# A change to a kernel

A Trainium2 kernel in raw Bass. Each change is traced through the code before it is run; then its result is given, and at the end why.

## The inputs

From the reference program:

~~~python
D_MODEL = 1024
BATCH = 1
SEQ = 256
DEPTH = 2
GRID_W = 64
CTX_LEN = 256
HEAD_DIM = 64
N_MOD = 6
NORM_EPS = 1e-6
ROPE_BASE = 10000.0
BLOCK = 128
HY_GROUPS = 4
HY_WIDTH = HY_GROUPS * HEAD_DIM
HY_ORDER = 2
HY_BANDS = 16
HY_EMB_DIM = 1 + 2 * HY_BANDS
HY_FILTER_WIDTH = 64
HY_SHORT_CONV = 3
HY_DECAY_MIN = 3.07
HY_DECAY_MAX = 15.35
WA_Q_HEADS = 8
WA_KV_HEADS = 2
WA_GROUP = WA_Q_HEADS // WA_KV_HEADS
WINDOW = 128
DA_HEADS = 4
DA_QK_DIM = 32
DA_V_DIM = 2 * DA_QK_DIM
DA_LAMBDA_BASE = 0.8
DA_LAMBDA_AMP = 0.6
DA_LAMBDA_RATE = 0.3
HY_COLS = (HY_ORDER + 1) * HY_WIDTH
WA_Q_COLS = WA_Q_HEADS * HEAD_DIM
WA_KV_COLS = WA_KV_HEADS * HEAD_DIM
WA_COLS = WA_Q_COLS + 2 * WA_KV_COLS
DA_QK_COLS = DA_HEADS * 2 * DA_QK_DIM
DA_COLS = 2 * DA_QK_COLS + DA_HEADS * DA_V_DIM
IN_COLS = HY_COLS + WA_COLS + DA_COLS
MIX_WIDTH = HY_WIDTH + WA_Q_COLS + DA_HEADS * DA_V_DIM
PEER_HEADS = 8
N_KEYS = 128
N_EXPERTS = N_KEYS * N_KEYS
PEER_TOPK = 16
PEER_QDIM = 256
~~~

The reference program's inputs, by name, type and shape:

~~~text
x: float32 [1, 256, 1024]
c: float32 [1, 1024]
ctx: float32 [1, 256, 1024]
c_ctx: float32 [1024]
w_mod: float32 [2, 1024, 6144]
b_mod: float32 [2, 6144]
norm1_g: float32 [2, 1024]
w_in: float32 [2, 1024, 2304]
hy_conv_w: float32 [2, 3, 768]
hy_conv_b: float32 [2, 768]
hy_w1: float32 [2, 33, 64]
hy_b1: float32 [2, 64]
hy_freq: float32 [2, 64]
hy_w2: float32 [2, 64, 64]
hy_b2: float32 [2, 64]
hy_w3: float32 [2, 64, 1024]
hy_decay: float32 [2, 2, 2, 256]
hy_bias: float32 [2, 2, 256]
wa_sink: float32 [2, 8]
da_lq1: float32 [2, 32]
da_lk1: float32 [2, 32]
da_lq2: float32 [2, 32]
da_lk2: float32 [2, 32]
da_norm_g: float32 [2, 64]
w_out: float32 [2, 1024, 1024]
norm2_g: float32 [2, 1024]
peer_wq: float32 [2, 1024, 2048]
peer_keys: float32 [2, 8, 2, 128, 128]
peer_u: float32 [2, 16384, 1024]
peer_v: float32 [2, 16384, 1024]
final_g: float32 [1024]
~~~

## The kernel

This version passes the check below. Parts that the changes do not touch are left out, as marked.

~~~python
import math
from contextlib import ExitStack
import concourse.bass as bass
import numpy as np
from concourse import mybir
F32 = mybir.dt.float32
U32 = mybir.dt.uint32
ALU = mybir.AluOpType
ACT = mybir.ActivationFunctionType
AX = mybir.AxisListType.X
P = 128
D = 1024
KD = D // P
SEQ = 256
LAYERS = 2
GRID_W = 64
EPS = 1e-6
HYW = 256
HY_COLS = 3 * HYW
# ... lines 20 to 28 left out
HEADS = 8
TOPK = 16
# ... lines 31 to 37 left out
LAT, CTX = (0, 1), (2, 3)
# ... lines 39 to 41 left out
W_SLOTS, W_COLS = 3, 256
MOD_SLOTS = 4
U_ROWS, V_ROWS, DIAGS, BATCH = 6, 6, 4, 4
# ... lines 45 to 73 left out
def filter_units(l):
    return ([("f1", l)], [("f2", l)], [("f3", l, tt, o) for tt in range(2) for o in range(2)],
            [("sp", l, k) for k in range(5)])
def norm_units(l, ts):
    return [("n1", l, t) for t in ts] + [("n2", l, t) for t in ts] + [("n3", l, t) for t in ts] + \
        [("hT", l, ts, g) for g in range(2 * len(ts))]
def kv_units(l, ts):
    return [("K", l, ts, 0), ("V", l, ts, 0), ("K", l, ts, 1), ("K", l, ts, 2), ("V", l, ts, 1)]
def qkv_units(l, ts):
    out = []
    for u in [("Q", l, ts, 0), ("Q", l, ts, 1), ("Q", l, ts, 2), ("Q", l, ts, 3), ("K", l, ts, 0), ("V", l, ts, 0),
              ("Q", l, ts, 4), ("Q", l, ts, 5), ("K", l, ts, 1), ("K", l, ts, 2), ("V", l, ts, 1)]:
        out.append(u)
    if ts == LAT:
        turned, behind = [], []
        for u in out:
            turned.append(u)
            if u[0] in ("Q", "K"):
                behind.append(("r" + u[0],) + u[1:])
            if len(behind) > 2:
                turned.append(behind.pop(0))
        out = turned + behind
    return out
def hyena_units(l, ts):
    out = [("H", l, ts, b) for b in range(6)] + [("hb", l, ts, b) for b in range(6)]
    for o in range(2):
        out += [("fw", l, ts, o, m) for m in range(2)] + [("iv", l, ts, o)]
    return out
def attention_units(l, t):
    out = [("s", l, t, n) for n in range(AHEAD)]
    waiting = None
    for n in range(MAPS):
        if n + AHEAD < MAPS:
            out.append(("s", l, t, n + AHEAD))
        if n == WA_HEADS - 1:
            out.append(("sk", l, t))
        if n >= WA_HEADS and not has_pv(n):
            out.append(("cb", l, t, n + 1))
        if has_pv(n):
            out.append(("pt", l, t, n))
            if waiting is not None:
                out.append(("pv", l, t, waiting))
                if waiting == WA_HEADS - 1:
                    out.append(("tw", l, t))
            waiting = n
    return out + [("pv", l, t, waiting), ("t1", l, t), ("t2", l, t)]
def out_units(l, ts):
    out = []
    if len(ts) == 1:
        s = ts[0] // 2
        out += [("lb", l, ts, s, "gate1", 0), ("lb", l, ts, s, "a2", 1), ("lb", l, ts, s, "b2", 2)]
    else:
        out += [("lb", l, ts, 0, "gate1", 0), ("lb", l, ts, 1, "gate1", 1), ("lb", l, ts, 0, "a2", 2)]
    for t in ts:
        out += [("yT", l, ts, t, half) for half in range(2)]
    for n in range(4):
        out += [("wo", l, ts, n, t) for t in ts]
    if len(ts) == 2:
        out += [("lb", l, ts, 0, "b2", 0), ("lb", l, ts, 1, "a2", 1)]
    out += [("m1", l, t) for t in ts] + [("m2", l, t) for t in ts]
    for n, t in enumerate(ts):
        out.append(("m3", l, t))
        if len(ts) == 2 and n == 0:
            out.append(("lb", l, ts, 1, "b2", 2))
    return out + [("h2", l, ts, t, half) for t in ts for half in range(2)]
# ... lines 139 to 142 left out
def head_units(l, ts, h):
    return [("q", l, ts, h, 0), ("q", l, ts, h, 1), ("sc", l, ts, h)] + [("tk", l, t, h, p) for t in ts for p in range(6)]
COST = {"f1": 1, "f2": 1, "f3": 2, "sp": 2, "mk": 1, "mr": 1, "co": 1, "rr": 2, "rt": 1, "n1": 1, "n2": 1, "n3": 1.5,
        "hT": 1.2, "Q": 3.4, "K": 3.4, "V": 5, "H": 3.6, "rQ": 1.3, "rK": 1.3, "hb": 0.8, "fw": 2.6, "iv": 4.5,
        "s": 1.5, "sk": 0.3, "pt": 1.4, "pv": 1, "tw": 1.5, "t1": 2, "t2": 1.2, "lb": 0.1, "yT": 1.2, "wo": 3.4,
        "m1": 1, "m2": 1, "m3": 2.5, "h2": 1.2, "q": 2.5, "cb": 1, "sc": 1, "tk": 2}
def spread(units, first, last):
    total = sum(COST.get(u[0], 0.1) for u in units)
    done, out = 0.0, []
    for u in units:
        out.append((first + (last - first) * done / total, u))
        done += COST.get(u[0], 0.1)
    return out
def woven(*lists):
    return [u for _, u in sorted([x for n, units in enumerate(lists) for x in spread(units, 0.0, 1.0 + 1e-6 * n)],
                                 key=lambda x: x[0])]
# ... lines 159 to 176 stand in the diff
    l = QUEUE[q][0]
    out = []
    for h in range(1, HEADS):
        u = head_units(l, ts, h)
# ... lines 181 to 185 left out
def first_segment():
    T = TILE_ITEMS
    out = later_heads(0, (2,)) + later_heads(1, (0,)) + later_heads(2, (1, 3))
    hy, at, o, hd = hyena_units(0, LAT), attention_units(0, 0), out_units(0, (0,)), head_units(0, (0,), 0)
    out += timed(0, (norm_units(0, LAT)[6:], 0.5, 2.5), (qkv_units(0, LAT), 5, 28), (hy[0:6], 28, 40),
                 (hy[6:12], 40.5, 43), (hy[12:14], 45.2, 46.8), (hy[14:15], 49, 49), (hy[15:17], 51.5, 53),
                 (hy[17:18], 55.5, 55.5), (at[:-2], 57.5, 92), (at[-2:-1], 92.5, 92.5), (o[0:3], 95.1, 95.1),
# ... lines 193 to 195 left out
    a1, a3, o, hd = attention_units(0, 1), attention_units(0, 3), out_units(0, (1, 3)), head_units(0, (1, 3), 0)
# ... lines 197 to 202 left out
    n2, n0 = norm_units(1, (2,)), norm_units(1, LAT)
# ... lines 204 to 206 left out
    hy = hyena_units(1, LAT)
# ... lines 208 to 214 left out
def second_segment():
    T = TILE_ITEMS
    out = later_heads(4, (0,)) + later_heads(5, (1,))
    at, o, hd = attention_units(1, 1), out_units(1, (1,)), head_units(1, (1,), 0)
# ... lines 219 to 264 left out
TURNED = ordinals(lambda u: u[0] in ("rQ", "rK"))
# ... lines 266 to 277 left out
WINDOWED = ordinals(lambda u: u[0] == "f3")
# ... lines 279 to 297 left out
def build(nc, A, out):
    ctx = ExitStack()
    with ctx:
        def sb(name, shape, dt=F32):
            return ctx.enter_context(nc.sbuf_tensor("t_" + name, shape, dt))
        def sem(name):
            return ctx.enter_context(nc.semaphore(name))
        x_res = sb("x_res", [P, 4, D])
        area_y = sb("area_y", [P, 4, D])
        ring = sb("ring", [P, W_SLOTS * KD * W_COLS])
        rows = sb("rows", [P, (U_ROWS + V_ROWS) * D])
        hT = sb("hT", [P, KD, 256])
        h2T = sb("h2T", [P, KD, 256])
# ... lines 311 to 316 left out
        spec = sb("spec", [P, 5, 512])
        qpT = sb("qpT", [P, 512])
        sc_buf = sb("sc_buf", [P, 512])
        cands = sb("cands", [P, 512])
        idx = sb("idx", [P, 4, HEADS, TOPK], U32)
        gate = sb("gate", [P, 4, HEADS, TOPK])
# ... lines 323 to 355 left out
        rr = sb("rr", [P, 2])
# ... lines 357 to 378 left out
        bmod = rows[:, 8192:11264].rearrange("p (l r j) -> p l r j", l=LAYERS, r=3)
        mod_row = [rows[:, 11264 + n * 512:11776 + n * 512] for n in range(2)]
        qT_lat = qT[:, 0, :, :].rearrange("p b t -> p (b t)")
        g2_row = qT_lat[:, 0:1024].rearrange("p (l j) -> p l j", l=LAYERS)
# ... lines 383 to 387 left out
        w1_sb = keys_flat[0:EMB, 768:896].rearrange("p (l n) -> p l n", l=LAYERS)
        w2_sb = keys_flat[0:FW, 896:1024].rearrange("p (l n) -> p l n", l=LAYERS)
        f_z1 = [gate5[0:FW, 512 * l:512 * l + 256] for l in range(LAYERS)]
        f_z2 = [gate5[0:FW, 512 * l + 256:512 * l + 512] for l in range(LAYERS)]
        f_dec = [room_m[:, 0:1024], area_y[:, 1, :]]
        f_win = [area_y[:, 0, :], room_m[:, 1024:2048]]
# ... lines 394 to 401 stand in the diff
        rope_rep = area_y[:, 0, :].rearrange("p (a t c) -> p a t c", a=4, t=2)
        x_flat = x_res[:, 0:2, :].rearrange("p t n -> p (t n)")
        def hyena_room(ts):
            return x_flat if ts == CTX else room_m
        def conv_out(ts, b):
            return hyena_room(ts)[:, b * 256:(b + 1) * 256]
        def spectrum(ts, n):
            return hyena_room(ts)[:, n * 512:(n + 1) * 512].rearrange("p (m c) -> p m c", m=2)
        turn_in = [room_m[:, 1536 + n * 256:1792 + n * 256] for n in range(3)]
        turn_tmp = room_m[:, 2304:2560]
        p_buf = room_m[:, 0:2048].rearrange("p (n k) -> p n k", n=4)
# ... lines 413 to 420 stand in the diff
        mod_scr = nc.dram_tensor("mod_scr", (LAYERS, 2, 6 * D), F32, kind="Internal").ap()
        spec_scr = nc.dram_tensor("spec_scr", (P, 5, 512), F32, kind="Internal").ap()
# ... lines 423 to 425 left out
        first_in = sem("first_in")
        filter_in = sem("filter_in")
        x_in = sem("x_in")
# ... lines 429 to 433 left out
        bmod_in = sem("bmod_in")
        mod_used = sem("mod_used")
# ... lines 436 to 442 stand in the diff
        rope_rows = sem("rope_rows")
        keys_in = sem("keys_in")
# ... lines 445 to 455 left out
        win_arg = sem("win_arg")
        win_done = sem("win_done")
        fsum_ready = sem("fsum_ready")
# ... lines 459 to 494 left out
        def wait_group(eng, u):
            eng.wait_ge(pe_group, GROUP_AT[u] + 1)
        def wait_taken(eng, u):
            eng.wait_ge(freed_sem[emptied_by(u)], FREED_COUNT[u])
        def wait_some(eng, signal, count):
            if count > 0:
                eng.wait_ge(signal, count)
        def wait_room_m(eng, u):
            wait_some(eng, y_hy, count_before(HYENA, u))
            wait_some(eng, pv_done, count_before(PV, u))
            wait_some(eng, x_added, count_before(X_ADDED, u))
            wait_some(eng, h2_ready, count_before(MODULATED, u))
            wait_some(eng, mixed, count_before(MIXED, u))
# ... lines 508 to 513 stand in the diff
            return bank[GROUP_AT[u] % BANKS]
        def wslot(key):
            s = LOAD_AT[key] % W_SLOTS
# ... lines 517 to 531 left out
                for _, u in STAGES[2 + 2 * part]:
                    program_unit(u)
        first_list = [
# ... lines 535 to 544 stand in the diff
            (dag[:, :, :], A["da_norm_g"].unsqueeze(0).to_broadcast([P, LAYERS, 64])),
            (mask[:, 0, :], A["k_mask"][:, 0, P:2 * P]), (mask[:, 1, :], A["k_mask"][:, 1, 0:P]),
        ]
        for n, name in enumerate(("da_lq1", "da_lk1", "da_lq2", "da_lk2")):
            rest_list.append((lam_v[:, n, :], A[name].rearrange("l d -> (l d)").unsqueeze(0)
                              .to_broadcast([P, LAYERS * 32])))
        conv_list = []
        for l in range(LAYERS):
            for j in range(3):
                conv_list.append((conv_w[:, l, j, :], A["hy_conv_w"][l, j, :].rearrange("(b p) -> p b", p=P)))
            conv_list.append((conv_w[:, l, 3, :], A["hy_conv_b"][l, :].rearrange("(b p) -> p b", p=P)))
        bmod_list = []
        for l in range(LAYERS):
            for c in range(4):
                src = A["b_mod"][l].rearrange("(r c j) -> r c j", r=3, c=4)[:, c, :]
                bmod_list.append((bmod[32 * c:32 * c + 2, l, :, :], src.unsqueeze(0).to_broadcast([2, 3, 512])))
            for c in range(2):
                src = A["norm2_g"][l:l + 1, c * 512:(c + 1) * 512]
                bmod_list.append((g2_row[32 * c:32 * c + 2, l, :], src.to_broadcast([2, 512])))
        FIRST, FILTER, REST, BMOD = [16 * len(x) for x in (first_list, filter_list, rest_list + conv_list, bmod_list)]
        SCR_COL = {"gate1": 2, "b2": 3, "a2": 4, "gate5": 5}
        def scr_row(l, s, what):
            v = SCR_COL[what]
            return mod_scr[l, s:s + 1, v * D:(v + 1) * D].to_broadcast([P, D])
        block = ctx.enter_context(nc.Block())
        @block.sync
        def _(sp):
            def load_weights(n):
                kind, l, ts, c = LOADS[n]
                src = {"in": A["w_in"], "out": A["w_out"], "q": A["peer_wq"]}[kind]
                sp.dma_start(wslot(LOADS[n]), src[l].rearrange("(k p) c -> p k c", p=P)
# ... lines 576 to 585 stand in the diff
            for dst, src in rest_list:
                sp.dma_start(dst, src).then_inc(rest_in, 16)
# ... lines 588 to 596 stand in the diff
                    l, r = u[1], u[2]
                    sp.wait_ge(rows_ready, ROWS[u])
                    for c in range(4):
# ... lines 600 to 613 stand in the diff
                    for t in LAT:
                        sp.dma_start(x_res[:, t, :], A["x"][0, t * P:(t + 1) * P, :]).then_inc(lat_in, 16)
# ... lines 616 to 628 stand in the diff
                elif kind == "lb":
                    _, l, ts, s, what, row = u
                    wait_room_m(sp, u)
                    wait_spilled(sp, l)
                    sp.dma_start(m_row[row], scr_row(l, s, what)).then_inc(bc_in[row], 16)
                elif kind == "ldf":
                    wait_room_m(sp, u)
                    sp.dma_start(m_row[0], A["final_g"].unsqueeze(0).to_broadcast([P, D])).then_inc(fg_in, 16)
                elif kind == "z3":
                    t = u[2 - 1]
                    sp.wait_ge(out_ready, FINAL[u])
                    sp.dma_start(out[0, t * P:(t + 1) * P, :], area_y[:, t, :]).then_inc(out_sent, 16)
# ... lines 641 to 649 left out
        def _(pe):
# ... lines 651 to 662 left out
            def transposes(ps, blocks):
                for n, src in enumerate(blocks):
                    last = nc.tensor.transpose(ps[:, n * P:(n + 1) * P], src, ident[:, :])
# ... lines 666 to 671 left out
            def unit(u):
# ... lines 673 to 676 left out
                elif kind == "f2":
                    pe.wait_ge(sin_done, SINES["f1", u[1]])
                    ps = open_group(u)
                    close(nc.tensor.matmul(ps[0:FW, 0:256], w2_sb[:, u[1], :], f_z1[u[1]], start=True, stop=True))
                elif kind == "f3":
                    _, l, tt, o = u
# ... lines 683 to 685 left out
                    close(nc.tensor.matmul(ps[:, :], f_z2[l][:, tt * P:(tt + 1) * P], w3_sb[l][:, o * 512:(o + 1) * 512],
                                           start=True, stop=True))
                elif kind == "sp":
                    _, l, k = u
                    pe.wait_ge(fsum_ready, WINDOWED["f3", l, 1, 1])
                    ps = open_group(u)
# ... lines 692 to 698 stand in the diff
                    n, which = SLABS[u] - 1, 3 * l + r
                    if n == 0:
                        pe.wait_ge(c_ready, 1)
# ... lines 702 to 704 left out
                    for c in range(4):
                        last = nc.tensor.matmul(sum_bank[which % 2][32 * c:32 * c + 32, :], c_act[:, kk, :],
                                                mod_slab[n % MOD_SLOTS][:, c * 512:(c + 1) * 512],
                                                start=kk == 0, stop=kk == KD - 1)
                    last.then_inc(mod_used, 1)
                elif kind == "co":
# ... lines 711 to 718 left out
                elif kind == "hT":
                    _, l, ts, g = u
                    T = len(ts)
                    wait_some(pe, y_hy, count_before(HYENA, u))
                    pe.wait_ge(xn_ready, NORMED["n3", l, ts[-1]])
# ... lines 724 to 726 left out
                elif kind in ("Q", "K", "H"):
                    _, l, ts, b = u
                    T = len(ts)
# ... lines 730 to 733 left out
                    for kk in range(KD):
                        last = nc.tensor.matmul(ps[:, 0:T * P], w[:, kk, c:c + P], hT[:, kk, 0:T * P],
                                                start=kk == 0, stop=kk == KD - 1)
                    close(last)
                elif kind == "V":
# ... lines 739 to 743 left out
                    for n in range(len(ts)):
                        for kk in range(KD):
                            last = nc.tensor.matmul(ps[:, n * width:(n + 1) * width], hT[:, kk, n * P:(n + 1) * P],
# ... lines 747 to 756 left out
                elif kind == "hb":
# ... lines 758 to 760 left out
                    transposes(ps, [conv_out(ts, b)[:, tt * P:(tt + 1) * P] for tt in range(2)])
                elif kind == "fw":
                    _, l, ts, o, m = u
                    if o == 0:
                        wait_taken(pe, ("hb", l, ts, 5))
                    else:
                        pe.wait_ge(z_ready, Z_HALF["iv", l, ts, 0])
# ... lines 768 to 774 stand in the diff
                elif kind == "iv":
                    _, l, ts, o = u
                    pe.wait_ge(rest_in, REST)
                    pe.wait_ge(y_spec, Y_SPEC["fw", l, ts, o, 1])
                    ps = open_group(u)
                    for tt in range(2):
                        for m in range(2):
                            for n, mat in enumerate((dft_c, dft_i)):
                                last = nc.tensor.matmul(ps[:, tt * HYW:(tt + 1) * HYW], mat[:, m, tt * P:(tt + 1) * P],
                                                        spectrum(ts, n)[:, m, :], start=m == 0 and n == 0,
                                                        stop=m == 1 and n == 1)
                    close(last)
                elif kind == "s":
# ... lines 788 to 804 left out
                    last = nc.tensor.matmul(ps[:, 0:width], qT[part, t // 2, b, (t % 2) * P:(t % 2 + 1) * P],
                                            kT[part, kb, keys], start=True, stop=not masked)
                    if masked:
                        far = slice((1 - t) * P, (2 - t) * P)
                        last = nc.tensor.matmul(ps[:, far], ident[:, :], mask[:, t, :], start=False, stop=True)
# ... lines 810 to 818 left out
                elif kind == "pv":
# ... lines 820 to 829 left out
                    for k, c in enumerate(tiles):
                        last = nc.tensor.matmul(ob[:, h * 64:(h + 1) * 64], pT_buf[:, pt_slot(n) % 2, k * P:(k + 1) * P],
                                                v_sb[:, c, col:col + 64], start=k == 0, stop=k == len(tiles) - 1)
                    last.then_inc(pv_done, 1)
# ... lines 834 to 839 left out
                elif kind == "wo":
# ... lines 841 to 845 left out
                    for kk in range(KD):
                        last = nc.tensor.matmul(ps[:, 0:W_COLS], hT[:, kk, c:c + P], w[:, kk, :],
# ... lines 848 to 854 left out
                elif kind == "q":
                    _, l, ts, h, a = u
                    W = len(ts) * P
# ... lines 858 to 860 left out
                    for kk in range(KD):
                        last = nc.tensor.matmul(ps[:, 0:W], w[:, kk, a * P:(a + 1) * P], h2T[:, kk, 0:W],
                                                start=kk == 0, stop=kk == KD - 1)
                    close(last)
                elif kind == "sc":
                    _, l, ts, h = u
                    W = len(ts) * P
# ... lines 868 to 870 left out
                    for k in range(len(ts)):
                        for a in range(2):
                            last = nc.tensor.matmul(ps[:, (2 * k + a) * P:(2 * k + a + 1) * P],
# ... lines 874 to 876 left out
            def tick(i, lo, hi):
                n = i - MM_AT
                if lo <= n < hi:
                    q, k = n // TILE_ITEMS, n % TILE_ITEMS
                    if k == 0:
                        if q == 0:
                            pe.wait_ge(rows_ready, 3 * LAYERS)
# ... lines 884 to 887 left out
                    for r in range(2):
                        tok = slice(64 * r, 64 * r + 64)
                        for c in range(2):
                            last = nc.tensor.matmul(sum_bank[r][64 * c:64 * c + 64, :], diag[tok, n % DIAGS, :],
                                                    v_rows[n % V_ROWS][tok, c * 512:(c + 1) * 512],
                                                    start=k == 0, stop=k == TILE_ITEMS - 1)
                    last.then_inc(v_used, 1)
            pe.wait_ge(first_in, FIRST)
            through("pe", unit, tick)
        @block.scalar
        def _(act):
            def freed(ins):
                ins.then_inc(act_freed, 1)
            def unit(u):
                kind = u[0]
                if kind in ("f1", "f2"):
                    act.wait_ge(sin_arg, SINES[u])
# ... lines 905 to 921 stand in the diff
                                               at(u)[:, :].rearrange("p (a t) -> p a t", a=2), ACT.Copy))
                elif kind in ("n1", "m1", "z1"):
                    l, t = (LAYERS - 1, u[1]) if kind == "z1" else u[1:3]
# ... lines 925 to 930 left out
                    elif t in CTX:
                        act.wait_ge(x_in, 32)
                    else:
                        act.wait_ge(lat_in, 32)
                    nc.scalar.activation(area_y[:, t, :], x_res[:, t, :], ACT.Square, accum_out=ss[:, t:t + 1]) \
# ... lines 936 to 945 left out
                elif kind in ("Q", "K"):
                    _, l, ts, b = u
                    W = len(ts) * P
                    if ts == LAT:
# ... lines 950 to 953 left out
                        dst = turn_in[(TURNED[r] - 1) % 3]
                    elif kind == "Q":
                        dst = qT[:, 1, b, :]
                    else:
                        dst = kT[:, b, ts[0] * P:ts[0] * P + W]
                    wait_group(act, u)
                    freed(nc.scalar.activation(dst, at(u)[:, 0:W], ACT.Copy))
                elif kind == "V":
                    _, l, ts, j = u
                    width = P * (j + 1)
                    wait_group(act, u)
                    freed(nc.scalar.activation(v_sb[:, ts[0]:ts[-1] + 1, j * P:j * P + width],
# ... lines 966 to 974 stand in the diff
                    width = 512 if t < 2 else 256
                    if n == 0:
                        wait_room_m(act, u)
                        act.wait_ge(fsum_ready, 8)
# ... lines 979 to 985 left out
                    freed(nc.scalar.activation(p_buf[:, n % 4, 0:width], at(u)[:, 0:width], ACT.Exp,
                                               bias=nm[:, n:n + 1], scale=WA_SCALE if n < WA_HEADS else DA_SCALE,
                                               accum_out=lsum[:, n:n + 1]))
                elif kind == "lm":
# ... lines 990 to 1005 left out
                elif kind == "q":
                    _, l, ts, h, a = u
                    W = len(ts) * P
                    wait_group(act, u)
                    freed(nc.scalar.activation(qpT[:, a * W:(a + 1) * W], at(u)[:, 0:W], ACT.Copy))
                elif kind == "sc":
                    W = len(u[2]) * 2 * P
# ... lines 1013 to 1019 left out
            def tick(i, lo, hi):
# ... lines 1021 to 1026 left out
                if lo <= n < hi and n % TILE_ITEMS == TILE_ITEMS - 1:
# ... lines 1028 to 1030 left out
                    for r in range(2):
                        for c in range(2):
                            nc.scalar.activation(area_y[64 * r:64 * r + 64, t, c * 512:(c + 1) * 512],
                                                 sum_bank[r][64 * c:64 * c + 64, :], ACT.Copy).then_inc(acc_out, 1)
                n = i - DIAG_AT
                if lo <= n < hi:
# ... lines 1037 to 1039 left out
                    nc.scalar.activation(diag[:, n % DIAGS, :], ident2[:, :], ACT.Copy,
                                         scale=wgt[:, n // BATCH % 4, n % BATCH:n % BATCH + 1]).then_inc(diag_ready, 1)
            act.wait_ge(first_in, FIRST)
            nc.scalar.activation(c_tmp[:, :], c_raw[:, :], ACT.Exp, scale=-1.0).then_inc(c_exp, 1)
            through("act", unit, tick)
        @block.gpsimd
        def _(pool):
# ... lines 1047 to 1051 left out
            def power(dst, src, count, n):
                pool.wait_ge(ms_ready, n)
                nc.gpsimd.tensor_tensor(dst, src, mhalf[:, 0:count], ALU.pow).then_inc(rstd_ready, 1)
            def unit(u):
                kind = u[0]
                if kind == "mk":
                    n = SLABS[u] - 1
                    if n + MOD_SLOTS < len(slabs):
                        pool.wait_ge(mod_used, n + 1)
# ... lines 1061 to 1066 left out
            def tick(i, lo, hi):
                n = i
                if lo <= n < hi:
                    l, t = QUEUE[n // TILE_ITEMS]
                    h, j = n // TOPK % HEADS, n % TOPK
                    if n == 0:
                        pool.wait_ge(rows_ready, 3 * LAYERS)
                        wait_spilled(pool, LAYERS - 1)
                        wait_group(pool, ("co", 1))
# ... lines 1076 to 1080 left out
                    pool.indirect_dma_start(u_rows[n % U_ROWS], None, A["peer_u"],
# ... lines 1082 to 1084 left out
                if lo <= n < hi:
                    l, t = QUEUE[n // TILE_ITEMS]
                    h, j = n // TOPK % HEADS, n % TOPK
                    if n >= V_ROWS:
                        pool.wait_ge(v_used, n - V_ROWS + 1)
                    stand_alone(pool)
# ... lines 1091 to 1096 stand in the diff
            pool.wait_ge(pool_c, 1)
            through("pool", unit, tick)
        @block.vector
        def _(dve):
            V = nc.vector
            counts = {}
            def done(ins, signal=dve_c):
                counts[signal.name] = counts.get(signal.name, 0) + 1
                ins.then_inc(signal, 1)
                dve.wait_ge(signal, counts[signal.name])
            def freed(ins):
                done(ins, dve_freed)
            def top_k(u):
                _, l, t, h, part = u
                k = [ts for ts in ((2,), (0,), (1, 3), (1,)) if ("sc", l, ts, h) in POSITION and t in ts][0].index(t)
# ... lines 1112 to 1115 left out
                if part in (0, 1):
# ... lines 1117 to 1119 left out
                    if a == 0:
                        wait_taken(dve, ("sc", l, ts, h))
# ... lines 1122 to 1160 left out
                else:
# ... lines 1162 to 1166 left out
                    done(V.tensor_scalar(gate[:, t, h, :], ebest[:, :], rbest[:, 0:1], None, ALU.mult), top_ready)
            def unit(u):
                kind = u[0]
                if kind in ("f1", "f2"):
                    l, n = u[1], 0 if kind == "f1" else 1
                    wait_group(dve, u)
                    wait_some(dve, sin_done, SINES[u] - 1)
                    freed(V.tensor_scalar(f_arg, at(u)[0:FW, 0:256], fcol[:, l, 1 + n:2 + n], fcol[:, l, 0:1],
                                          ALU.add, ALU.mult))
                    done(V.tensor_scalar(f_rnd, f_arg, 1.0 / (2.0 * math.pi), ROUND, ALU.mult, ALU.add))
                    done(V.tensor_scalar(f_rnd, f_rnd, -ROUND, None, ALU.add))
                    done(V.scalar_tensor_tensor(f_arg, f_rnd, -C1, f_arg, ALU.mult, ALU.add))
                    done(V.scalar_tensor_tensor(f_arg, f_rnd, -C2, f_arg, ALU.mult, ALU.add))
# ... lines 1180 to 1194 stand in the diff
                    if n == 0:
                        dve.wait_ge(bmod_in, BMOD)
                    dve.wait_ge(mod_used, KD * (n + 1))
                    if n >= 2:
                        wait_some(dve, rows_out[n % 2], 64 * sum(1 for k in range(n % 2, n, 2) if k % 3 > 0))
                        if (n - 2) % 3 == 0:
                            wait_group(dve, ("co", (n - 2) // 3))
                    row = mod_row[n % 2]
                    ins = V.tensor_tensor(row, sum_bank[n % 2][:, :], bmod[:, l, r, :], ALU.add)
                    if r == 2:
                        done(ins)
                        ins = V.scalar_tensor_tensor(row[0:64, :], row[0:64, :], 1.0, g2_row[0:64, l, :],
                                                     ALU.add, ALU.mult)
                    done(ins, rows_ready)
                elif kind == "co":
# ... lines 1210 to 1215 left out
                    scale = modc[:, l, 2:4, :, :].rearrange("p c j s -> p (c j) s")
# ... lines 1217 to 1242 left out
                elif kind == "n3":
                    _, l, t = u
                    dve.wait_ge(rstd_ready, POWER["n2", l, t])
# ... lines 1246 to 1255 left out
                elif kind in ("rQ", "rK"):
                    _, l, ts, b = u
                    p = 0 if b < (4 if kind == "rQ" else 1) else 2
                    dst = qT[:, 0, b, :] if kind == "rQ" else kT[:, b, 0:256]
# ... lines 1260 to 1272 left out
                elif kind == "fw":
                    _, l, ts, o, m = u
                    re, im = at(u)[:, 0:HYW], at(u)[:, HYW:2 * HYW]
                    yre, yim, tmp = spectrum(ts, 0)[:, m, :], spectrum(ts, 1)[:, m, :], spectrum(ts, 3)[:, 0, :]
# ... lines 1277 to 1280 left out
                    h = [spec[:, k, o * HYW:(o + 1) * HYW] for k in (m, 2 + m, 4 if m == 0 else 1)]
                    wait_group(dve, u)
                    done(V.tensor_tensor(yre, re, h[0], ALU.mult))
                    done(V.tensor_tensor(tmp, im, h[1], ALU.mult))
                    done(V.tensor_tensor(yre, yre, tmp, ALU.subtract))
                    done(V.tensor_tensor(yim, re, h[1], ALU.mult))
                    freed(V.tensor_tensor(tmp, im, h[2], ALU.mult))
# ... lines 1288 to 1294 stand in the diff
                    dve.wait_ge(hyb_in, 16 * (l + 1))
# ... lines 1296 to 1302 stand in the diff
                    width = 512 if t < 2 else 256
                    wait_group(dve, u)
                    done(V.tensor_reduce(mx[:, n:n + 1], at(u)[:, 0:width], AX, ALU.max))
# ... lines 1306 to 1310 left out
                elif kind == "sk":
                    done(V.tensor_tensor(esink[:, :], nm[:, 0:WA_HEADS], sinks[:, u[1], :], ALU.add), sink_arg)
                elif kind == "cb":
# ... lines 1314 to 1316 left out
                    done(V.reciprocal(rr[:, 0:1], lsum[:, n:n + 1]))
# ... lines 1318 to 1390 left out
            def tick(i, lo, hi):
# ... lines 1392 to 1409 left out
                if lo <= n < hi and n % TILE_ITEMS == TILE_ITEMS - 1:
# ... lines 1411 to 1414 left out
                    done(V.tensor_tensor(area_y[:, t, :], area_y[:, t, :], gate5[:, :], ALU.mult))
                    done(V.tensor_tensor(x_res[:, t, :], x_res[:, t, :], area_y[:, t, :], ALU.add), x_upd)
            done(V.memset(rows[:, 8192:11264], 0.0))
            done(V.memset(qT_lat[:, 0:1280], 0.0), zeroed)
            dve.wait_ge(first_in, FIRST)
            dve.wait_ge(c_exp, 1)
            done(V.tensor_scalar(c_tmp[:, :], c_tmp[:, :], 1.0, None, ALU.add))
# ... lines 1422 to 1424 left out
            done(V.tensor_tensor(ident2[:, :], ident[:, 0:64], ident[:, 64:128], ALU.add))
            for p, m in enumerate((16, 8)):
                src = ident[:, :].rearrange("p (g b m) -> p g b m", b=2, m=m)
                dst = perm[:, p, :].rearrange("p (g b m) -> p g b m", b=2, m=m)
# ... lines 1429 to 1435 stand in the diff
    n = 2 * SEQ
    t = np.arange(SEQ)
    ang = 2.0 * np.pi * ((t[:, None] * t[None, :]) % n) / n
# ... lines 1439 to 1509 left out
~~~

## The check

Each version is built for the chip and then run in the instruction-level simulator with its race detector on. The run must end, and the outputs must be finite and agree with the reference within bounds. A version can fail by a data race, a semaphore race, a deadlock, NaN or inf, wrong values, a read of memory that it has not written, or a refusal by the build. The simulator fills memory that was never written with NaN and refuses most reads of bytes that still belong to an earlier tile.

## Change 1, to the kernel above

~~~diff
--- before.py
+++ after.py
@@ -159,18 +159,20 @@
 def mod_units(l, r):
     return [("mk", l, r, kk) for kk in range(KD)] + [("mr", l, r)]
 def before_experts():
-    f1, f0 = filter_units(1), filter_units(0)
+    f0, f1 = filter_units(0), filter_units(1)
     m = mod_units(0, 0)
-    norms = [("n1", 0, 2), ("n1", 0, 3), ("n2", 0, 2), ("n2", 0, 3), ("n3", 0, 2), ("n3", 0, 3)]
-    out = f1[0] + f0[0] + m[0:2] + f1[1] + f0[1] + m[2:3] + f1[2] + m[3:5] + norms[0:4] + f1[3] + norms[4:6] + \
-        m[5:7] + f0[2] + m[7:] + [("co", 0)] + [("hT", 0, CTX, g) for g in range(4)] + [("lm",)]
     mods = mod_units(0, 1) + mod_units(0, 2) + mod_units(1, 0) + [("co", 1)] + mod_units(1, 1) + mod_units(1, 2)
-    out += woven(qkv_units(0, CTX), mods[0:12]) + f0[3] + [("ldk", 0), ("ldr",)]
-    hyena = hyena_units(0, CTX)
-    out += woven(attention_units(0, 2), hyena[0:12] + [("rr",), ("rt", 0), ("rt", 1)] + hyena[12:], mods[12:32])
-    out += [("ldx",), ("ldg", 0)]
-    out += woven(out_units(0, (2,)) + head_units(0, (2,), 0)[0:3], mods[32:])
-    return out + norm_units(0, LAT)[0:6] + head_units(0, (2,), 0)[3:]
+    out = f0[0] + f1[0] + m[0:2] + [("n1", 0, 2), ("n1", 0, 3)] + m[2:3] + f0[1] + f1[1] + m[3:4] + \
+        [("n2", 0, 2), ("n2", 0, 3)] + m[4:5] + [("n3", 0, 2), ("n3", 0, 3)] + m[5:] + [("co", 0)]
+    out += [("hT", 0, CTX, g) for g in range(4)]
+    hy, qkv, at = hyena_units(0, CTX), qkv_units(0, CTX), attention_units(0, 2)
+    o, hd = out_units(0, (2,)), head_units(0, (2,), 0)
+    out += woven(hy[0:6], f0[2] + f0[3], mods[0:6]) + [("lm",)]
+    out += woven(qkv[0:4], hy[6:12] + f1[2] + f1[3], mods[6:10]) + [("ldk", 0), ("ldr",)]
+    out += woven(qkv[4:], hy[12:], mods[10:18]) + [("ldx",), ("ldg", 0)]
+    out += woven(at, [("rr",), ("rt", 0), ("rt", 1)], mods[18:30])
+    out += woven(o[0:9], mods[30:34])
+    return out + woven(o[9:] + hd[0:3], mods[34:]) + norm_units(0, LAT)[0:6] + hd[3:]
 def timed(start, *parts):
     return [x for units, first, last in parts for x in spread(units, start + first, start + last)]
 def later_heads(q, ts):
@@ -394,8 +396,9 @@
         f_hw = room_m[:, 2048:2560]
         f_arg = room_m[0:FW, 2560:2816]
         f_rnd = room_m[0:FW, 2816:3072]
-        f_sum = x_res[:, 0, :].rearrange("p (t n) -> p t n", t=2)
-        f_dif = x_res[:, 1, :].rearrange("p (t n) -> p t n", t=2)
+        f_sum = [sc_buf[:, :], qpT[:, :]]
+        f_dif = [cands[:, :], gate[:, :, :, :].rearrange("p t h j -> p (t h j)")]
+        spec_stage = [area_y[:, 1, n * 512:(n + 1) * 512] for n in range(2)]
         w3_sb = [v_sb[0:FW, :, :].rearrange("p t c -> p (t c)")[:, 0:1024],
                  kT[0:FW, :, :].rearrange("p b t -> p (b t)")[:, 0:1024]]
         rope_raw = area_y[:, 1, 0:384].rearrange("p (t c) -> p t c", t=2)
@@ -413,8 +416,10 @@
         pT_buf = room_m[:, 2048:3072].rearrange("p (n k) -> p n k", n=2)
         m_row = [room_m[:, n * D:(n + 1) * D] for n in range(3)]
         sc_left = cands[:, 256:512].rearrange("p (a k) -> p a k", a=2)
-        lam_v = h2T[:, 0, :].rearrange("p (n c) -> p n c", n=4)
-        hyt = hT[:, :, :].rearrange("p k t -> p (k t)")[:, 0:2 * HY_COLS].rearrange("p (t c) -> p t c", t=2)
+        lam_v = h2T[:, 7, :].rearrange("p (n c) -> p n c", n=4)
+        def hyt(ts):
+            room = h2T if ts == CTX else hT
+            return room[:, :, :].rearrange("p k t -> p (k t)")[:, 0:2 * HY_COLS].rearrange("p (t c) -> p t c", t=2)
         bank = [ctx.enter_context(nc.psum_tensor(f"bank{b}", [P, 512], F32)) for b in range(8)]
         wa_bank, da_bank = bank[4], bank[5]
         sum_bank = bank[6:8]
@@ -436,7 +441,7 @@
         rows_ready = sem("rows_ready")
         rows_out = [sem(f"rows_out{n}") for n in range(2)]
         mod_ready = sem("mod_ready")
-        spec_out = sem("spec_out")
+        spec_out = [sem(f"spec_out{n}") for n in range(2)]
         spec_in = sem("spec_in")
         hyb_in = sem("hyb_in")
         rope_in = sem("rope_in")
@@ -508,6 +513,9 @@
         def wait_spilled(eng, l):
             for n in range(2):
                 eng.wait_ge(rows_out[n], 64 * (l + 1))
+        def wait_spec_out(eng):
+            for n in range(2):
+                eng.wait_ge(spec_out[n], 48 - 16 * n)
         def stand_alone(eng):
             eng.nop(nofuse=True)
         def at(u):
@@ -535,10 +543,10 @@
             (c_raw[:, :], A["c_cols"]), (ident[:, :], A["k_ident"]), (w1_sb, A["hy_w1"]), (w2_sb, A["hy_w2"]),
             (feat, A["k_feat"]), (fcol[:, :, :], A["fcol"]), (cols[:, :], A["k_cols"]),
         ]
-        filter_list = [(f_dec[1], A["hy_decay"][1].unsqueeze(0).to_broadcast([P, 1024])), (w3_sb[1], A["hy_w3"][1]),
+        filter_list = [(f_dec[0], A["hy_decay"][0].unsqueeze(0).to_broadcast([P, 1024])), (w3_sb[0], A["hy_w3"][0]),
                        (dft_c[:, :, :], A["k_dft_c"]), (dft_s[:, :, :], A["k_dft_s"]), (dft_cn, A["k_dft_cn"]),
                        (dft_s0, A["k_dft_s0"]),
-                       (f_dec[0], A["hy_decay"][0].unsqueeze(0).to_broadcast([P, 1024])), (w3_sb[0], A["hy_w3"][0])]
+                       (f_dec[1], A["hy_decay"][1].unsqueeze(0).to_broadcast([P, 1024])), (w3_sb[1], A["hy_w3"][1])]
         rest_list = [
             (g1[:, :, :], A["g1"]), (dft_i[:, :, :], A["k_dft_i"]), (iota16[:, :], A["k_iota"]),
             (sinks[:, :, :], A["wa_sink"].unsqueeze(0).to_broadcast([P, LAYERS, WA_HEADS])),
@@ -576,10 +584,10 @@
                              [:, :, c * W_COLS:(c + 1) * W_COLS]).then_inc(w_in_slot[n % W_SLOTS], 16)
             for dst, src in first_list:
                 sp.dma_start(dst, src).then_inc(first_in, 16)
+            for t in CTX:
+                sp.dma_start(x_res[:, t, :], A["ctx"][0, (t - 2) * P:(t - 1) * P, :]).then_inc(x_in, 16)
             for dst, src in filter_list:
                 sp.dma_start(dst, src).then_inc(filter_in, 16)
-            for t in CTX:
-                sp.dma_start(x_res[:, t, :], A["ctx"][0, (t - 2) * P:(t - 1) * P, :]).then_inc(x_in, 16)
             sp.wait_ge(zeroed, 1)
             for dst, src in bmod_list:
                 sp.dma_start(dst, src).then_inc(bmod_in, 16)
@@ -588,9 +596,9 @@
             for dst, src in conv_list:
                 sp.dma_start(dst, src, allow_slow_non_contiguous=True).then_inc(rest_in, 16)
             sp.dma_start(hy_bias[:, :, :], A["hy_bias"][0].unsqueeze(0).to_broadcast([P, 2, HYW])).then_inc(hyb_in, 16)
+            sp.wait_ge(mod_used, 3)
             for n in range(W_SLOTS):
                 load_weights(n)
-            bc_count = [0, 0, 0]
             def unit(u):
                 kind = u[0]
                 if kind == "mr" and u[2] > 0:
@@ -600,14 +608,15 @@
                         col = r * 2048 + c * 512
                         sp.dma_start(mod_scr[l, :, col:col + 512], mod_row[(3 * l + r) % 2][32 * c:32 * c + 2, :]) \
                             .then_inc(rows_out[(3 * l + r) % 2], 16)
-                elif u == ("sp", 1, 4):
+                elif kind == "sp" and u[1] == 1:
+                    k = u[2]
                     wait_taken(sp, u)
-                    sp.dma_start(spec_scr, spec[:, :, :]).then_inc(spec_out, 16)
+                    sp.dma_start(spec_scr[:, k, :], spec_stage[k % 2]).then_inc(spec_out[k % 2], 16)
                 elif kind == "ldk":
-                    wait_group(sp, ("sp", 0, 4) if u[1] == 0 else ("sc", 0, (1, 3), HEADS - 1))
+                    wait_group(sp, ("sp", 1, 4) if u[1] == 0 else ("sc", 0, (1, 3), HEADS - 1))
                     sp.dma_start(keysT[:, :, :], A["keysT"][u[1]]).then_inc(keys_in, 16)
                 elif kind == "ldr":
-                    sp.wait_ge(fsum_ready, 8)
+                    wait_spec_out(sp)
                     sp.dma_start(rope_raw, A["k_rope"]).then_inc(rope_in, 16)
                 elif kind == "ldx":
                     sp.wait_ge(y_hy, 1)
@@ -616,13 +625,13 @@
                 elif kind == "ldg":
                     q = u[1]
                     l, t = QUEUE[q]
-                    wait_group(sp, ("f3", 0, 1, 1))
+                    wait_group(sp, ("f3", 1, 1, 1))
                     wait_some(sp, x_upd, q)
                     wait_spilled(sp, l)
                     sp.dma_start(gate5[:, :], scr_row(l, t // 2, "gate5")).then_inc(gate5_in, 16)
                 elif kind == "ldc":
                     sp.wait_ge(y_hy, 2)
-                    sp.wait_ge(spec_out, 16)
+                    wait_spec_out(sp)
                     sp.dma_start(spec[:, :, :], spec_scr).then_inc(spec_in, 16)
                     sp.dma_start(hy_bias[:, :, :], A["hy_bias"][1].unsqueeze(0).to_broadcast([P, 2, HYW])) \
                         .then_inc(hyb_in, 16)
@@ -692,7 +701,7 @@
                     mat = [dft_c[:, :, 0:P], dft_c[:, :, P:256], dft_s0, dft_s[:, :, P:256], dft_cn][k]
                     rhs = f_dif if k in (2, 3) else f_sum
                     for tt in range(2):
-                        last = nc.tensor.matmul(ps[:, :], mat[:, tt, :], rhs[:, tt, :], start=tt == 0, stop=tt == 1)
+                        last = nc.tensor.matmul(ps[:, :], mat[:, tt, :], rhs[tt], start=tt == 0, stop=tt == 1)
                     close(last)
                 elif kind == "mk":
                     _, l, r, kk = u
@@ -768,7 +777,7 @@
                     ps = open_group(u)
                     for n, mat in enumerate((dft_c, dft_s)):
                         for tt in range(2):
-                            z = hyt[:, tt, 512:768] if o == 0 else spectrum(ts, 2)[:, tt, :]
+                            z = hyt(ts)[:, tt, 512:768] if o == 0 else spectrum(ts, 2)[:, tt, :]
                             last = nc.tensor.matmul(ps[:, n * HYW:(n + 1) * HYW], mat[:, tt, m * P:(m + 1) * P], z,
                                                     start=tt == 0, stop=tt == 1)
                     close(last)
@@ -905,17 +914,18 @@
                     nc.scalar.activation((f_z1 if kind == "f1" else f_z2)[u[1]], f_arg, ACT.Sin).then_inc(sin_done, 1)
                 elif kind == "f3" and u[3] == 0:
                     _, l, tt, o = u
-                    act.wait_ge(win_arg, 2)
-                    if l == 0:
-                        act.wait_ge(fsum_ready, WINDOWED["f3", 1, tt, 1])
+                    act.wait_ge(win_arg, l + 1)
+                    if l == 1:
+                        act.wait_ge(fsum_ready, WINDOWED["f3", 0, tt, 1])
                     nc.scalar.activation(f_win[tt], f_dec[l], ACT.Exp, scale=cols[:, tt:tt + 1]).then_inc(win_done, 1)
                 elif kind == "sp":
                     _, l, k = u
                     wait_group(act, u)
-                    if l == 0 and k == 0:
-                        act.wait_ge(spec_out, 16)
+                    if l == 1 and k >= 2:
+                        act.wait_ge(spec_out[k % 2], 16 * (k // 2))
                     scale = cols[:, 4:5] if k in (0, 2, 4) else cols[:, 5:6]
-                    freed(nc.scalar.activation(spec[:, k, :], at(u)[:, :], ACT.Copy, scale=scale))
+                    freed(nc.scalar.activation(spec_stage[k % 2] if l else spec[:, k, :], at(u)[:, :], ACT.Copy,
+                                               scale=scale))
                 elif kind == "rt":
                     wait_group(act, u)
                     freed(nc.scalar.activation(ropeT[:, 2 * u[1]:2 * u[1] + 2, :],
@@ -966,9 +976,9 @@
                                                at(u)[:, 0:len(ts) * width].rearrange("p (t c) -> p t c", c=width),
                                                ACT.Copy))
                 elif kind == "hb":
-                    b = u[3]
+                    _, l, ts, b = u
                     wait_group(act, u)
-                    freed(nc.scalar.activation(hyt[:, :, b * P:(b + 1) * P],
+                    freed(nc.scalar.activation(hyt(ts)[:, :, b * P:(b + 1) * P],
                                                at(u)[:, 0:256].rearrange("p (t c) -> p t c", t=2), ACT.Copy))
                 elif kind == "s":
                     _, l, t, n = u
@@ -1091,6 +1101,7 @@
                     pool.indirect_dma_start(v_rows[n % V_ROWS], None, A["peer_v"],
                                             bass.IndirectOffsetOnAxis(idx[:, t, h, j:j + 1], 0)) \
                         .then_inc(v_in[n % V_ROWS], 16)
+            pool.wait_ge(first_in, FIRST)
             for n in range(MOD_SLOTS):
                 load_slab(n)
             nc.gpsimd.memset(mhalf[:, :], -0.5).then_inc(pool_c, 1)
@@ -1180,15 +1191,15 @@
                     done(V.tensor_scalar(f_arg, f_arg, PI_IN, -PI_IN, ALU.min, ALU.max), sin_arg)
                 elif kind == "f3":
                     _, l, tt, o = u
-                    if l == 0:
-                        wait_group(dve, ("sp", 1, 4))
+                    if l == 1:
+                        wait_group(dve, ("sp", 0, 4))
                     dve.wait_ge(win_done, WIN_EXPS["f3", l, tt, 0])
                     wait_group(dve, u)
                     freed(V.tensor_tensor(f_hw, at(u)[:, :], f_win[tt][:, o * 512:(o + 1) * 512], ALU.mult))
                     c = slice(o * HYW, (o + 1) * HYW)
                     done(V.tensor_scalar(f_hw[:, HYW:512], f_hw[:, HYW:512], cols[:, 2 + tt:3 + tt], None, ALU.mult))
-                    done(V.tensor_tensor(f_sum[:, tt, c], f_hw[:, 0:HYW], f_hw[:, HYW:512], ALU.add))
-                    done(V.tensor_tensor(f_dif[:, tt, c], f_hw[:, 0:HYW], f_hw[:, HYW:512], ALU.subtract), fsum_ready)
+                    done(V.tensor_tensor(f_sum[tt][:, c], f_hw[:, 0:HYW], f_hw[:, HYW:512], ALU.add))
+                    done(V.tensor_tensor(f_dif[tt][:, c], f_hw[:, 0:HYW], f_hw[:, HYW:512], ALU.subtract), fsum_ready)
                 elif kind == "mr":
                     l, r = u[1], u[2]
                     n = 3 * l + r
@@ -1288,7 +1299,7 @@
                     done(V.tensor_tensor(yim, yim, tmp, ALU.add), y_spec)
                 elif kind == "iv":
                     _, l, ts, o = u
-                    z = hyt[:, :, 512:768] if o == 0 else spectrum(ts, 2)
+                    z = hyt(ts)[:, :, 512:768] if o == 0 else spectrum(ts, 2)
                     tmp = spectrum(ts, 3)
                     dst = spectrum(ts, 2) if o == 0 else area_y[:, ts[0]:ts[-1] + 1, 0:HYW]
                     wait_taken(dve, ("hb", l, ts, 5))
@@ -1296,7 +1307,7 @@
                     done(V.tensor_tensor(tmp, z, hy_bias[:, o:o + 1, :].to_broadcast([P, 2, HYW]), ALU.mult))
                     wait_group(dve, u)
                     freed(V.tensor_tensor(tmp, tmp, at(u)[:, :].rearrange("p (t c) -> p t c", t=2), ALU.add))
-                    done(V.tensor_tensor(dst, tmp, hyt[:, :, o * HYW:(o + 1) * HYW], ALU.mult),
+                    done(V.tensor_tensor(dst, tmp, hyt(ts)[:, :, o * HYW:(o + 1) * HYW], ALU.mult),
                          z_ready if o == 0 else y_hy)
                 elif kind == "s":
                     _, l, t, n = u
@@ -1429,7 +1440,7 @@
                 for b in range(2):
                     done(V.tensor_copy(dst[:, :, b, :], src[:, :, 1 - b, :]), perm_ready if b else dve_c)
             dve.wait_ge(filter_in, FILTER)
-            for l in (1, 0):
+            for l in range(LAYERS):
                 done(V.scalar_tensor_tensor(f_dec[l], f_dec[l], -1.0, f_dec[l], ALU.mult, ALU.max), win_arg)
             through("dve", unit, tick)
 def _tables():
~~~

### Trace

1. Hunks in order.
 - `before_experts` is reordered: layer 0 filters come first, ctx hyena runs before and beside QKV, and `mods` (46 units) are re-sliced.
 - `f_sum`/`f_dif` move from `x_res` tiles 0 and 1 to `sc_buf`, `qpT`, `cands`, `gate`. `spec_stage` is new in `area_y[:, 1]`.
 - `lam_v` moves to `h2T[:, 7]`. `hyt(ts)` is `h2T` for CTX and `hT` for LAT.
 - `spec_out` becomes two semaphores, with `wait_spec_out`.
 - `filter_list` is reordered, the ctx load moves earlier, `mod_used >= 3` gates the weight loads, and `bc_count` goes.
 - The SP `sp` unit spills per k. `ldk`, `ldr`, `ldg`, `ldc` change their waits.
 - PE indexing of `rhs[tt]` and `hyt(ts)` changes. ACT changes in `f3`, `sp`, `hb`. Pool gains a wait on `first_in`. DVE changes in `f3`, `iv` and the `win_arg` loop.

2. `mods` slices. `mod_units(0,1)` is 0..8, `(0,2)` is 9..17, `(1,0)` is 18..26, `co 1` is 27, `(1,1)` is 28..36, `(1,2)` is 37..45. The slices 0:6, 6:10, 10:18, 18:30, 30:34, 34: cover all 46 once. `hy` is cut 0:6, 6:12, 12:; `qkv` 0:4, 4:; `o` 0:9, 9:; `hd` 0:3, 3:. Nothing is lost or doubled.

3. Can SP block on `ldg`? It does `wait_spilled(sp, 0)`, which needs both `rows_out` at 64. These come from the SP units `mr (0,1)`, index 8, on `rows_out[1]`, and `mr (0,2)`, index 17, on `rows_out[0]`. Index 17 lies in `mods[10:18]`, woven before `ldg`. The `lb` units of `o[0:3]` come before index 36, `mr (1,1)`, so no later spill feeds their count. DVE waits at n=4 for 64 and at n=5 for 64, both already issued. No cycle.

4. `sp.wait_ge(mod_used, 3)` stands before the weight loads. PE reaches its third `mk` after two `f1` groups and `m[0:2]`. Those need `first_in`, slabs 0..2 from Pool and `c_ready` from DVE. DVE waits `filter_in` before its units, and SP issued that list earlier. `x_in`, `bmod_in` and `rest_in` are also issued earlier. Pool needs only `first_in`. The wait ends.

5. Spill counts. SP adds 16 to `spec_out[k % 2]`: k = 0, 2, 4 give 48 and k = 1, 3 give 32. `48 - 16 * n` gives 48 and 32. ACT at k=2 waits `spec_out[0] >= 16`, at k=3 `spec_out[1] >= 16`, at k=4 `spec_out[0] >= 32`. Can two DMAs on one semaphore be in flight? The k=2 DMA needs `wait_taken(sp, u)`, and ACT writes that stage only after the k=0 DMA has its full 16. The Trainium skill's DMA page says only the full count means landed; it warns of two DMAs sharing a semaphore, and here they never overlap.

6. `spec_stage` lies on `f_dec[1]`. Its last reader is the ACT Exp of `f3 (1,1,0)`. ACT writes the stage after group `sp (1,0)`, which PE opens after `fsum_ready` 8, which lies behind `win_done` of that Exp. `rope_raw` is loaded behind `wait_spec_out`, and `rope_rep` in tile 0 is written after `f_win[0]` is spent.

7. `f_sum`/`f_dif`: `WINDOWED` gives layer 0 ordinals 1..4 and layer 1 5..8, and PE waits 4 and 8. Each array is written [P,512] in two halves c = 0:256 and 256:512, both before the read. DVE in layer 1 waits group `sp (0,4)` before overwriting. ACT waits `WINDOWED["f3", 0, tt, 1]`, 2 and 4, before replacing `f_win[tt]`. `win_arg` for l is l+1, matching the new loop. Later writers `qpT` (ACT, group `q`), `sc_buf` (group `sc`), `cands`, `gate` (DVE, `tk`) all follow `sp (1,4)` in PE order. An alias of `feat`, `dft_cn` or `dft_s0` in these buffers would matter; their lines are left out. `keys_flat` has 768 columns below `w1_sb`, exactly 3 x 256, and `ldk` waits `sp (1,4)`, which fits them living there.

8. `hyt(CTX)` takes 2 x 768 = 1536 columns of `h2T`, k = 0..5; `lam_v` takes 1792..2047. No overlap even if `lm` runs late. `hb` may now run while PE still reads `hT` for Q, K, V, and it writes `h2T`, so nothing collides. `h2` of (2,) comes behind `yT`, the attention and `y_hy`; the last `hyt` read is the DVE multiply that raises `y_hy`.

9. Ctx hyena lives in `x_res` tiles 0, 1. The old sums there are gone, so H beside `f3` meets none of them. `ldx` waits `y_hy >= 1`. H needs `conv_w` from `rest_in`; the DVE wait for it is in left-out lines, probably in `co` for `g1`, which still precedes H.

10. `fw` of layer 0 reads `spec`. Even without the left-out lines, PE waits `hb 5` taken on ACT, and `sp (0,4)` precedes `hb` in ACT order (`f0[3]` is in the earlier weave), so its count covers it. Layer 1 no longer writes `spec` directly; `ldc` loads it after `y_hy >= 2` and both spills.

11. `w3_sb[0]` in `v_sb` is read by `f0[2]`, before any V. `w3_sb[1]` is `kT` columns 0:1024; the first K unit is in `qkv[4:]`, after `f1[2]`. `qkv[0:4]` are Q0..Q3, writing `qT[:, 1]`, away from `g2_row` in `qT[:, 0]`. `gate5` holds `f_z1`, `f_z2`; `ldg` waits `f3 (1,1,1)`, the last reader.

12. Weight loads follow `LOADS`, whose construction is left out; H now comes before Q for CTX. The slot index comes from `LOAD_AT`, a lookup by key, which suggests derivation from the order. `bc_count` has no use in any printed line.

13. `n1` on ctx writes `area_y` tiles 2, 3 behind `x_in` 32. `n3` and `hT` precede the `iv` write of those tiles. LAT `n1` writes tiles 0, 1 after `rt` was copied out by the same ACT engine.

14. No fault follows from the printed lines. The riskiest new access is the layer 1 reuse of `spec_stage` and of the sum buffers; `act.wait_ge(spec_out[k % 2], 16 * (k // 2))` and `wait_group(dve, ("sp", 0, 4))` close them. What remains is the left-out aliases and waits. The forecast is a pass.

Verdict before the run: it passes the check (chance of passing: 77 in 100).

### Result

The version passed the check. It also gave the right result on a Trainium2 chip.

## Why change 1 passed

A near version deadlocked:

~~~text
DeadlockException: Deadlock detected!
simulate(): machine quiescent with 17 timeline(s) still parked — deadlock:
  Core 0: SP waits for an instruction of its own.
  Core 0: SP is stuck at I-149 (EventSemaphore, just before kernel.py:631): rows_out0 (Sem119) is 0 and must be >= 64. SP I-152 (DMACopy, kernel.py:609) would add 16, but comes 2 instructions after this wait, on the same engine; 7 more instructions would add to it.
  Core 0: PE is stuck at I-1257 (EventSemaphore, just before kernel.py:856): w_in_slot0
~~~

From that version to this one:

~~~diff
--- before.py
+++ after.py
@@ -170,6 +170,6 @@
     out += woven(hy[0:6], f0[2] + f0[3], mods[0:6]) + [("lm",)]
     out += woven(qkv[0:4], hy[6:12] + f1[2] + f1[3], mods[6:10]) + [("ldk", 0), ("ldr",)]
-    out += woven(qkv[4:], hy[12:], mods[10:17]) + [("ldx",), ("ldg", 0)]
-    out += woven(at, [("rr",), ("rt", 0), ("rt", 1)], mods[17:30])
+    out += woven(qkv[4:], hy[12:], mods[10:18]) + [("ldx",), ("ldg", 0)]
+    out += woven(at, [("rr",), ("rt", 0), ("rt", 1)], mods[18:30])
     out += woven(o[0:9], mods[30:34])
     return out + woven(o[9:] + hd[0:3], mods[34:]) + norm_units(0, LAT)[0:6] + hd[3:]
~~~

The change re-slices `mods` around `ldg`, and SP runs its units in program order. At `("ldg", 0)` SP does `wait_spilled(sp, l)` with l = 0, so `rows_out[0]` and `rows_out[1]` must each reach 64. SP itself adds these counts, with four DMAs of 16 in each `mr` unit with r > 0. Unit `mr (0,1)`, index 8 of `mods`, feeds `rows_out[1]`. Unit `mr (0,2)`, index 17, feeds `rows_out[0]`. `woven(qkv[4:], hy[12:], mods[10:18])` includes index 17 before `ldg`, so the wait has its increments ahead of it.

The near version slices `mods[10:17]` and moves `mr (0,2)` behind `ldg`. The message fits: `rows_out0` is 0, must be >= 64, and I-152 comes two instructions later on SP. I-152 plus "7 more" makes eight DMAs, four from `mr (0,2)` and four from `mr (1,1)`. PE's stall on `w_in_slot0` is likely a consequence, since SP also issues the weight loads.

The deciding rule, read from the code and stated by the message, is that an engine cannot pass a wait whose only increments it issues later. The reused `spec_stage` is held by `act.wait_ge(spec_out[k % 2], 16 * (k // 2))`; no run of a version without that wait is shown.

The trace in hindsight. The forecast was right. Step 3 decided it: it placed index 17 in `mods[10:18]` before `ldg` and matched both semaphores to their `mr` units, the exact point where the near version hangs. The recount agrees: 46 units, 48 and 32 on `spec_out`, 1536 columns of `h2T`.

Step 9's "probably in `co` for `g1`" is a guess. Step 12's "suggests derivation from the order" and step 7's aliases of `feat`, `dft_cn` and `dft_s0` rest on left-out lines. The pass and the right result on the chip show no failure from these doubts, without showing which lines close them. Step 14 names the staging and sum buffers as the riskiest access, although the slice boundary in step 3 had the thinner margin, one unit.

To carry over. When a change re-slices or reorders a unit list that one engine runs in order, check for each wait on that engine that enough increments it issues itself on that semaphore stand earlier, counting list indices at each slice boundary.
